# A change to a kernel

A Trainium2 kernel in Tile. Each change is traced through the code before it is run; then its result is given, and at the end why.

## The inputs

From the reference program:

~~~python
D_MODEL = 1024
BATCH = 1
SEQ = 1024
DEPTH = 2
GLA_HEADS = 4
GLA_DK = 64
GLA_DV = 128
GLA_GATE_RANK = 16
GLA_TAU = 16.0
GLA_CHUNK = 64
MLA_HEADS = 4
MLA_NOPE = 128
MLA_ROPE = 64
MLA_V = 128
MLA_Q_RANK = 256
MLA_KV_RANK = 128
ROPE_THETA = 10000.0
ATTN_BLOCK = 128
D_GLA = GLA_HEADS * GLA_DV
D_MLA = MLA_HEADS * MLA_V
D_MIX = D_GLA + D_MLA
D_FF = 4 * D_MODEL
N_MOD = 6
RMS_EPS = 1e-6
IN_SIZES = (GLA_HEADS * GLA_DK, GLA_HEADS * GLA_DK, D_GLA, D_GLA, GLA_GATE_RANK,
            MLA_Q_RANK, MLA_KV_RANK, MLA_ROPE)
D_IN = sum(IN_SIZES)
DEPTH_2 = 1
CHUNK = 64
EPS = 1e-6
D_MIX_2 = D_MODEL
HEAD_DIM = 64
A_WIDTH = 3 * D_MIX_2 // 8
A_HEADS = A_WIDTH // HEAD_DIM
A_BLOCK = 128
B_WIDTH = 3 * D_MIX_2 // 8
B_HEADS = B_WIDTH // HEAD_DIM
CONV_WIDTH = 4
LRU_C = 8.0
C_WIDTH = D_MIX_2 - A_WIDTH - B_WIDTH
C_GROUP_DIM = 16
C_GROUPS = C_WIDTH // C_GROUP_DIM
C_STATE = 64
OFF_A_U = 0
OFF_A_V = OFF_A_U + A_WIDTH
OFF_B_X = OFF_A_V + A_WIDTH
N_GROUPS = 4
TOP_K = 2
def setup_inputs(seed=0):
    out = dict(first_inputs(seed))
    for name, value in second_inputs(seed + 1).items():
        if name != "x":
            out[name + "_2"] = value
    return out
def setup_inputs(seed=0):
    import zlib
    import numpy as np
    out = dict(_drawn_inputs(seed))
    spreads = {}
    factors = {'gla_out_norm': 5.075,
     'q_a_norm': 8.0,
     'kv_a_norm': 7.131,
     'q_norm_nope': 8.0,
     'k_norm_nope': 8.0,
     'q_norm_rope': 8.0,
     'k_norm_rope': 8.0,
     'norm_mix_g_2': 4.18,
     'a_v_norm_g_2': 8.0,
     'a_spatial_b_2': 8.0,
     'b_conv_b_2': 4.822,
     'b_rg_b_2': 8.0,
     'b_ig_b_2': 8.0,
     'c_a_re_2': 8.0,
     'c_glu_b_2': 8.0,
     'mix_out_norm_g_2': 5.119,
     'norm_ffn_g_2': 4.619,
     'router_group_b_2': 7.712,
     'router_expert_b_2': 23.343,
     'final_norm_g_2': 8.302}
    for name, (base, spread) in spreads.items():
        noise = np.random.default_rng([zlib.crc32(name.encode()), seed]).standard_normal(out[name].shape)
        drawn = base * np.exp(spread * noise) if base else spread * noise
        out[name] = jnp.asarray(drawn.astype(out[name].dtype))
    for name, factor in factors.items():
        out[name] = (out[name] * factor).astype(out[name].dtype)
    return out
~~~

## The kernel

This version passes the check below. Parts that the changes do not touch are left out, as marked.

~~~python
import numpy as np
from contextlib import ExitStack
import concourse.bass as bass
import concourse.tile as tile
from concourse import mybir
F32 = mybir.dt.float32
F32R = mybir.dt.float32r
I32 = mybir.dt.int32
AF = mybir.ActivationFunctionType
OP = mybir.AluOpType
AX = mybir.AxisListType
PSUM = bass.MemoryType.PSUM
DRAM = bass.MemoryType.DRAM
D = 1024
S = 1024
HALF = 512
EPS = 1e-6
NT = 8
# ... lines 19 to 25 left out
GLA_LEVELS = (64, 32, 16, 8, 4, 2, 1)
def host_constants():
    p = np.arange(128)
    c = {}
    c["k_ident"] = np.eye(128, dtype=np.float32)
    lv = []
    for m in GLA_LEVELS:
# ... lines 33 to 48 stand in the diff
class Base:
    def __init__(self, nc, tc, ctx, I):
        self.nc, self.tc, self.ctx, self.I = nc, tc, ctx, I
        e = ctx.enter_context
        self.cp = e(tc.tile_pool(name="cp", bufs=1))
        self.sb = e(tc.tile_pool(name="sb", bufs=1))
        self.pp = e(tc.tile_pool(name="pp", bufs=1, space=PSUM))
        self.dr = e(tc.tile_pool(name="dr", bufs=1, space=DRAM))
        self.cnt = {"X": 8, "Y": 8, "Z": 8, "M": 8, "e": 1, "t2": 4, "tg": 7, "a2": 4, "rl": 3, "bt": 4, "wr": 2, "wh": 2, "wl": 2}
        self.pcnt = {"ps": 4, "pS": 3, "pO": 1}
        self.R = ("X", "Y", "Z", "M")
# ... lines 60 to 64 left out
    def pg(self, tag, shape=(128, 1024), dt=F32):
        return self.sb.tile(list(shape), dt, tag=tag, name=self.nm(tag), bufs=self.cnt[tag])
    def t2(self, tag="t2", shape=(128, 512), dt=F32):
        return self.pg(tag, shape, dt)
    def ps(self, tag="ps", shape=(128, 512), dt=F32):
        return self.pp.tile(list(shape), dt, tag=tag, name=self.nm(tag), bufs=self.pcnt[tag])
    def small(self, tag, shape, dt=F32, bufs=4):
        return self.sb.tile(list(shape), dt, tag=tag, name=self.nm(tag), bufs=bufs)
    def const(self, name, shape, dt=F32):
        return self.cp.tile(list(shape), dt, tag=name, name=name)
    def load_const(self, name, src, shape, dt=F32, eng=None):
        t = self.const(name, shape, dt)
        (eng or self.nc.scalar).dma_start(t, src)
        return t
    def mm(self, out, lhsT, rhs, start=True, stop=True):
        self.nc.tensor.matmul(out, lhsT, rhs, start=start, stop=stop)
    def mm3(self, out, terms):
        n = len(terms)
        for i, (wh, wl, xh, xl) in enumerate(terms):
# ... lines 84 to 92 left out
    def act(self, *a, **k):
# ... lines 94 to 97 left out
        with self.tc.issue_after(self.tab):
            r = self.nc.scalar.activation(*a, **k)
        self.tab_ins.append(r.ins)
        return r
    def split(self, src, hi, lo):
        self.nc.scalar.activation(hi, src, AF.Copy)
        self.nc.vector.tensor_sub(lo, src, hi)
    def wpage(self, pieces, a, b, eng=None):
        raw = self.pg("wr", (128, a, b))
        for sel, src in pieces:
            self.last_w = (eng or self.nc.sync).dma_start(sel(raw) if sel else raw, src)
        hi, lo = self.pg("wh", (128, a, b), F32R), self.pg("wl", (128, a, b), F32R)
        self.split(raw, hi, lo)
        return hi, lo
    def wcols(self, w, c0, n=128):
        k = w.shape[0] // 128
        return self.wpage([(None, w[:, c0:c0 + n].rearrange("(k p) c -> p k c", p=128))], k, n)
    def rinv(self, psum, n, out, u=None):
        nc = self.nc
        if u is not None:
            self.act(u, psum, AF.Ln, scale=1.0 / n, bias=self.eps)
            self.act(u, u, AF.Exp, scale=-0.5)
            nc.scalar.activation(out, u, AF.Square)
            nc.vector.scalar_tensor_tensor(out, psum, n * EPS, out, op0=OP.add, op1=OP.mult)
            nc.vector.tensor_scalar(out, out, -0.5 / n, 1.5, op0=OP.mult, op1=OP.add)
            nc.vector.tensor_mul(out, out, u)
            return
        self.act(out, psum, AF.Ln, scale=1.0 / n, bias=self.eps)
        self.act(out, out, AF.Exp, scale=-0.5)
# ... lines 127 to 133 stand in the diff
        nc.vector.memset(self.eps, EPS)
        self.one = self.ones[:, 0:1]
    def sigmoid_(self, out, x):
        self.act(out, x, AF.Exp, scale=-1.0)
        self.act(out, out, AF.Ln, bias=self.one)
        self.act(out, out, AF.Exp, scale=-1.0)
class Block1(Base):
    def setup_block1(self):
        nc = self.nc
        self.hmask = self.const("hmask", (128, 2))
        self.hbias = self.const("hbias", (128, 2))
        for a in range(2):
            for r in range(2):
# ... lines 147 to 194 stand in the diff
        for j in js:
            p = self.ps("pO")
            for q in range(2):
                c0 = j * 1024 + q * 512
                acc = self.t2("rl")
                for kk in range(8 // kn):
                    raw = self.pg(tags[kk % len(tags)], (128, kn, 512))
                    r0 = 128 * kn * kk
                    nc.sync.dma_start(raw, I["w_ada"][l, r0:r0 + 128 * kn, c0:c0 + 512].rearrange("(k p) c -> p k c", p=128))
                    for i in range(kn):
                        kt = kn * kk + i
                        c = self.cnd[:, kt:kt + 1]
                        if kt == 0:
                            nc.vector.tensor_scalar_mul(acc, raw[:, i, :], c)
                        else:
                            nc.vector.scalar_tensor_tensor(acc, raw[:, i, :], c, acc, op0=OP.mult, op1=OP.add)
                    yield
                for i in range(4):
                    self.mm(p[:, 4 * q + i:4 * q + i + 1], acc[:, 128 * i:128 * i + 128], self.one)
            m = mod[:, 8 * j:8 * j + 8]
# ... lines 215 to 245 stand in the diff
        if spill:
            nc.gpsimd.dma_start(self.xd[kt][:, hf * HALF:hf * HALF + HALF], x)
        if kt == 0:
            self.sq = [self.t2("bt")]
            nc.scalar.activation(self.sq[0], x, AF.Square)
            return
        sq = self.t2()
        nc.scalar.activation(sq, x, AF.Square)
        if kt < NT - 1:
# ... lines 255 to 283 stand in the diff
            self.h[hf].append((hi, lo))
    def adaptive(self, l, j):
        return lambda kt: self.modc(l, j + 1, kt), lambda kt: self.modc(l, j, kt)
    def rope_tables(self):
        nc, I = self.nc, self.I
        pi = self.pg("wl", dt=I32)
        nc.gpsimd.dma_start(pi, I["positions"].to_broadcast([128, 1024]))
        fr = self.load_const("freq", I["k_freq"], (128, 1), eng=nc.gpsimd)
        ang = self.pg("wl")
        nc.vector.tensor_copy(ang, pi)
        nc.vector.tensor_scalar_mul(ang, ang, fr)
        k = self.pg("wh")
        magic = 12582912.0
        nc.vector.tensor_scalar_mul(k, ang, float(np.float32(1.0 / (2 * np.pi))))
# ... lines 298 to 300 left out
        c2 = float(np.float32(np.round((2 * np.pi - c1) * 2 ** 22) / 2 ** 22))
        c3 = float(np.float32(2 * np.pi - c1 - c2))
        self.two_pi = (c1, c2, c3)
        for c in self.two_pi:
            nc.vector.scalar_tensor_tensor(ang, k, -c, ang, op0=OP.mult, op1=OP.add)
        pic = float(np.float32(3.1415925))
# ... lines 307 to 309 left out
        hs = [slice(0, HALF), slice(HALF, S)]
        hp = self.hp = self.const("hp", (128, 1))
        nc.vector.memset(hp, float(np.float32(np.pi / 2)))
# ... lines 313 to 317 left out
        self.snd = self.dr.tile([128, 1024], F32, tag="snd", name="snd")
        self.csd = self.dr.tile([128, 1024], F32, tag="csd", name="csd")
        self.rope_sc = sn, cs
        with self.tc.issue_after(last.ins):
            with self.tc.issue_after(self.silu_ins.ins):
                nc.scalar.preload_act_table_set("natural_log_exp_and_others")
    def proj(self, page, hf, p, m=128):
        wh, wl = page
        self.mm3(p, [(wh[:, kt, :m], wl[:, kt, :m], *self.h[hf][kt]) for kt in range(NT)])
# ... lines 327 to 334 left out
    def mixer(self, l, side=None):
        nc, I = self.nc, self.I
        X, H0, H1, W = self.R
        lc = self.lc[l]
        w = I["w_in"][l]
        HS = [slice(0, HALF), slice(HALF, S)]
        def aside(n):
            if side is not None:
# ... lines 343 to 361 stand in the diff
                nc.vector.tensor_copy(raw[i][hf], p)
                aside(1)
                yield
        gq = [self.pg(X) for _ in range(2)]
        gk = [self.pg(X) for _ in range(2)]
        ready = set()
        def qk_units(T):
            for dst, c00, sc in ((gq, 0, 0.125), (gk, 256, 1.0)):
                page = self.wcols(w, c00 + 128 * T)
                for hf in range(2):
                    p = self.ps()
                    self.proj(page, hf, p)
                    nc.scalar.activation(dst[T][:, HS[hf]], p, AF.Copy, scale=sc)
                    aside(1)
                    yield
            ready.add(("qk", T))
# ... lines 378 to 383 left out
        def norms(hf):
            for srcs, dh, dl, gain, n in (((raw[0][hf], raw[1][hf]), mqh, mql, lc["qa"], 256),
                                          ((raw[2][hf],), [mkh], [mkl], lc["kva"], 128)):
                p = self.ps("pS")
                for i, t in enumerate(srcs):
                    sq = self.t2()
                    nc.scalar.activation(sq, t, AF.Square)
                    self.mm(p, self.ones, sq, start=(i == 0), stop=(i == len(srcs) - 1))
# ... lines 392 to 397 left out
        def decays(hf):
            wg = self.t2("rl", (128, 256))
            nc.gpsimd.dma_start(wg[64:80], I["w_gate_up"][l])
            for T in range(2):
                p = self.ps("pS")
# ... lines 403 to 411 left out
                for c in range(4):
                    cc = slice(128 * c, 128 * c + 128)
# ... lines 414 to 417 left out
        def pe_units():
            ppe = self.wpage([(lambda r, k=k: r[:, k, :].rearrange("p (h c) -> p h c", c=64), wq[:, k, :, 128:192]) for k in range(2)], 2, 256)
            for hf in range(2):
                p = self.ps()
                self.mm(p, self.dup[0:64, :], tga[hf][0:64, :])
                nc.scalar.activation(kpe[:, HS[hf]], p, AF.Copy)
                for i in range(2):
                    cc = slice(128 * i, 128 * i + 128)
                    p = self.ps()
                    self.mm3(p, [(ppe[0][:, k, cc], ppe[1][:, k, cc], mqh[k][:, HS[hf]], mql[k][:, HS[hf]]) for k in range(2)])
                    nc.scalar.activation(qpe[i][:, HS[hf]], p, AF.Copy)
                yield
            ready.add("pe")
        def ropes():
            while "pe" not in ready:
                yield
            for hf in range(2):
                cs = self.t2("rl")
                sn = self.t2("rl")
                nc.gpsimd.dma_start(cs, self.csd[:, HS[hf]])
                nc.gpsimd.dma_start(sn, self.snd[:, HS[hf]])
                for page, gain in ((kpe, lc["kr"]), (qpe[0], lc["qr"]), (qpe[1], lc["qr"])):
                    t = page[:, HS[hf]]
                    u, r = self.t2(), self.t2()
                    nc.scalar.activation(u, t, AF.Square)
                    p = self.ps("pS")
                    self.mm(p, self.blk, u)
                    self.rinv(p, 64, r, u)
                    nc.vector.scalar_tensor_tensor(t, t, gain, r, op0=OP.mult, op1=OP.mult)
                    self.mm(p, self.rot, t)
                    nc.vector.tensor_mul(u, p, sn)
# ... lines 449 to 458 stand in the diff
        gv = [self.pg(X) for _ in range(4)]
        def gv_units(hf):
            accs = [self.ps() for _ in range(4)]
            for k2 in range(4):
                wh, wl = self.wpage([(None, w[k2 * 256:k2 * 256 + 256, 512:1024].rearrange("(k p) c -> p k c", p=128))], 2, 512)
                for i in range(4):
                    ts = slice(i * 128, i * 128 + 128)
                    for j in range(2):
                        kt = 2 * k2 + j
                        hi, lo = self.h[hf][kt]
                        self.mm(accs[i], hi[:, ts], wh[:, j, :], start=(kt == 0), stop=False)
                        self.mm(accs[i], hi[:, ts], wl[:, j, :], start=False, stop=False)
                        self.mm(accs[i], lo[:, ts], wh[:, j, :], start=False, stop=(kt == 7))
                aside(1)
                yield
            for i in range(4):
                t = hf * 4 + i
                nc.vector.tensor_copy(gv[t // 2][:, (t % 2) * 512:(t % 2) * 512 + 512], accs[i])
            ready.add(("gv", hf))
# ... lines 478 to 481 left out
        def gla_in(hf, T):
            while ("qk", T) not in ready:
                yield
            hs = HS[hf]
            b = bt[T][hf]
            q, k = gq[T][:, hs], gk[T][:, hs]
            qm = [self.t2("tg") for _ in range(2)]
# ... lines 489 to 491 left out
            for a in range(2):
                p = self.ps("pS")
                for c in range(4):
                    cc = slice(128 * c, 128 * c + 128)
# ... lines 496 to 499 left out
            for li, m in enumerate(GLA_LEVELS):
# ... lines 501 to 512 left out
                eng = nc.gpsimd if li % 2 else nc.vector
# ... lines 514 to 516 left out
                p = self.ps("pS")
                for c in range(4):
                    self.mm(p[:, 128 * c:128 * c + 128].rearrange("p (a t) -> p a t", a=2), P[:, 128 * c:128 * c + 128], Rq[:, :, 64 * c:64 * c + 64])
                for a in range(2):
                    dst = att[a].rearrange("p (c n u m) -> p c n u m", c=4, u=2, m=m)[:, :, :, 1, :]
                    src = p.rearrange("p (c a n m) -> p c a n m", c=4, a=2, m=m)[:, :, a, :, :]
# ... lines 523 to 525 left out
        def gla_out(hf, T):
# ... lines 527 to 540 left out
            pkd = self.ps("pS")
# ... lines 542 to 550 left out
            for cp in range(2):
                po = self.ps("pS" if cp else "pO")
                for c in (2 * cp, 2 * cp + 1):
                    t = hf * 4 + c
                    cc = slice(128 * c, 128 * c + 128)
# ... lines 556 to 561 left out
                        pst = self.ps("pS", (128, 128))
# ... lines 563 to 570 left out
                sq = self.t2("tg")
                nc.scalar.activation(sq, po, AF.Square)
                pss = self.ps("pS")
# ... lines 574 to 576 left out
                nc.vector.scalar_tensor_tensor(r, po, lc["go"], r, op0=OP.mult, op1=OP.mult)
# ... lines 578 to 581 left out
        def go_units():
            for e in range(4):
                page = self.wcols(w, 1024 + 128 * e)
# ... lines 585 to 611 left out
        def mla_steps():
# ... lines 613 to 627 left out
            def mla_up(head):
                qn = self.pg(H1)
                kn = self.pg(H1)
                ups[head] = qn, kn
                for hf in range(2):
                    for dst, gain, terms in (
# ... lines 634 to 638 left out
                        sq = self.t2()
# ... lines 640 to 649 left out
            def attn_a(head, qb):
                qn, kn = ups[head]
# ... lines 652 to 661 left out
                    p = self.ps("ps" if live[0] else "pS")
# ... lines 663 to 679 left out
            def attn_b(head, qb, state_):
                prs, st = state_
                if qb % 4 == 0:
                    outs[head] = self.ps("pS" if live[0] else "pO"), self.t2("t2" if live[0] else "tg")
# ... lines 684 to 697 left out
                nc.scalar.activation(on[:, oc], out[:, oc], AF.Copy, scale=st[:, 5:6])
                if qb % 4 == 3:
# ... lines 700 to 704 left out
                    for j in range(4):
                        nc.tensor.transpose(pt[:, 128 * j:128 * j + 128], on[:, 128 * j:128 * j + 128], self.ident)
                    self.split(pt, mh[i][:, HS[hf]], ml[i][:, HS[hf]])
            items = [(h, q) for h in range(4) for q in range(8)]
            gates = [(h, hf) for h in range(4) for hf in range(2)]
            queue = []
            for i, it in enumerate(items):
# ... lines 712 to 715 left out
                queue.append((*it, attn_a(*it)))
                while len(queue) > (LAG1 if live[0] else LAG2):
                    attn_b(*queue.pop(0))
                if not live[0] and i % 2 and gates:
                    gla_gate(*gates.pop(0))
                yield
            for q in queue:
                attn_b(*q)
            assert not live[0]
            for g in gates:
# ... lines 726 to 731 stand in the diff
        for hf in range(2):
# ... lines 733 to 739 stand in the diff
                self.x_done(ct, hf, False)
            self.norm_T(hf, *self.adaptive(l, 3))
    def norm_T(self, hf, s1, sh):
        nc = self.nc
        V, G, ACT = nc.vector, nc.gpsimd, nc.scalar
        hs = slice(hf * HALF, hf * HALF + HALF)
        p = self.ps("pS")
        for i, t in enumerate(self.sq):
            self.mm(p, self.ones, t, start=(i == 0), stop=(i == 1))
        r = self.t2()
        self.rinv(p, D, r)
        def normed(kt, tag):
            a = self.t2(tag)
            V.scalar_tensor_tensor(a, self.x[kt][:, hs], s1(kt), r, op0=OP.mult, op1=OP.mult)
            ACT.activation(a, a, AF.Identity, bias=sh(kt))
            return a
        def put(op, src, page, eng):
            if page:
                pg = self.pg(page, dt=F32R)
                hi, lo = pg[:, 0:HALF], pg[:, HALF:]
            else:
                n = 2 * len(self.B.get(op, ()))
                hi, lo = (self.t2("tg" if n + i < 7 else "a2", dt=F32R) for i in range(2))
            ACT.activation(hi, src, AF.Copy)
            eng.tensor_sub(lo, src, hi)
            self.B.setdefault(op, []).append((hi, lo))
        if hf == 0:
            self.B, self.f0 = {}, []
            for kt in range(NT):
# ... lines 769 to 785 left out
    def mlp(self, l, following, side=None, early=None):
        nc, I = self.nc, self.I
        V, G, ACT = nc.vector, nc.gpsimd, nc.scalar
        HS = [slice(0, HALF), slice(HALF, S)]
# ... lines 790 to 796 left out
        def page(srcs):
# ... lines 798 to 827 left out
        for u in range(NPRE + 1):
            if u < NPRE:
                raw = self.pg("wr", (128, 8, 128))
# ... lines 831 to 839 left out
        def seven(K, js, fin, m1=None):
# ... lines 841 to 843 left out
            s1, s2, s4 = (self.t2("a2", (128, n, 128)) for _ in range(3))
# ... lines 845 to 869 left out
        raws = 0
        for u in range(16):
            K = []
            for k in range(2):
                raw = self.pg(("wr", "wr", "e")[raws % 3], (128, 4, 256))
# ... lines 875 to 937 left out
        def plain(f0, A, W, hfs, last=False, then=None):
            nonlocal nps
            acts, n = [], len(A)
            for i in range(n):
                raw = self.pg(W)
# ... lines 943 to 948 left out
            for hs in hfs:
                for q in range(4):
                    wh, wl = self.wpage([(None, wd[128 * f0:128 * (f0 + n), 256 * q:256 * q + 256].rearrange("(k p) c -> p k c", p=128))], n, 256)
                    for ct in (2 * q, 2 * q + 1):
                        cc = slice(128 * (ct % 2), 128 * (ct % 2) + 128)
                        for hf in hs:
                            p = self.ps(("ps", "pS")[nps % 7 % 2])
# ... lines 956 to 967 left out
        for j1, d, js in sorted(units):
            ready(j1)
            K = []
            for t in range(2):
                raw = self.pg("wr", (128, len(js), 256))
# ... lines 973 to 985 left out
class Block2(Block1):
    def setup_block2(self):
        nc, I = self.nc, self.I
        g = nc.gpsimd
        d = self.c2 = {}
        col = lambda a, n: a.rearrange("(k p) -> p k", p=128)
        t = self.const("cols2", (128, 33))
        c = 0
        for n, s, k in (("nm", "norm_mix_g_2", 8), ("vg", "a_v_norm_g_2", 3), ("cb", "b_conv_b_2", 3),
                        ("rb", "b_rg_b_2", 3), ("ib", "b_ig_b_2", 3), ("lam", "b_lambda_2", 3),
                        ("mo", "mix_out_norm_g_2", 8), ("gb", "c_glu_b_2", 2)):
            d[n] = t[:, c:c + k]
            g.dma_start(d[n], I[s][0].rearrange("(k p) -> p k", p=128))
            c += k
        t = self.const("c2cw", (128, 3, 4))
        for k in range(4):
            g.dma_start(t[:, :, k], I["b_conv_w_2"][0, k].rearrange("(t p) -> p t", p=128))
        d["cw"] = t
        d["R"] = self.const("c2R", (128, 8))
        dd = self.s5d = {}
        for n in ("xr", "xi", "yr", "yi", "pc", "ps"):
            dd[n] = self.dr.tile([128, 8, 128], F32, tag="s5" + n, name="s5" + n)
        dd["k"] = self.dr.tile([16, 16, 240], F32, tag="s5k", name="s5k")
        dd["m"] = self.dr.tile([128, 16, 128], F32, tag="s5m", name="s5m")
    def norm2(self):
        return lambda kt: self.c2["nm"][:, kt:kt + 1], None
    def s5_prep(self):
        nc, I = self.nc, self.I
        V, G, ACT = nc.vector, nc.gpsimd, nc.scalar
        dq = nc.gpsimd
        W = self.t2("tg", (128, 64, 8))
# ... lines 1017 to 1034 left out
        for _ in range(3):
# ... lines 1036 to 1043 left out
        V.tensor_copy(self.c2["R"], En[:, 8, :])
# ... lines 1045 to 1083 left out
        qr, qi = new(), new()
# ... lines 1085 to 1106 left out
        ct = self.t2("tg", (128, 2, 8, 16))
# ... lines 1108 to 1114 left out
        p = self.ps("pO")
# ... lines 1116 to 1122 left out
        lv = lambda t, lo, T0: t[:, lo:lo + 8, T0:T0 + 4].rearrange("p n t -> p t n")[:, :, :, None].to_broadcast([128, 4, 8, 16])
        mid = lambda t, i, T0: t[:, i, T0:T0 + 4, :][:, :, None, :].to_broadcast([128, 4, 8, 16])
        yp = {}
        kps = [self.ps("pS", (32, 512)) for _ in range(2)]
# ... lines 1127 to 1138 left out
                p = self.ps("pO")
# ... lines 1140 to 1212 left out
        raw = [self.pg(self.R[3]) for _ in range(2)]
# ... lines 1214 to 1221 left out
                p = self.ps("pS")
# ... lines 1223 to 1234 left out
        nc, I = self.nc, self.I
# ... lines 1236 to 1245 left out
            p = self.ps("pS")
# ... lines 1247 to 1253 left out
        ub = [self.ps("pS") for _ in range(2)]
        for T in range(4):
# ... lines 1256 to 1260 left out
        vr, vi, t1, t2 = (self.t2("tg") for _ in range(4))
# ... lines 1262 to 1267 left out
        wr, wi = self.t2("tg"), self.t2("tg")
        for T in range(4):
# ... lines 1270 to 1275 left out
        dr, di = sr[:, :, 1:128], si[:, :, 1:128]
        G.memset(sr[:, :, 0:1], 0.0)
        G.memset(si[:, :, 0:1], 0.0)
        t1, t2 = self.t2("tg"), self.t2("tg")
# ... lines 1280 to 1290 left out
            p = self.ps("pS")
# ... lines 1292 to 1306 left out
            p = self.ps("pS")
# ... lines 1308 to 1318 left out
        nc, I = self.nc, self.I
# ... lines 1320 to 1322 left out
        for hf in range(2):
            hs = slice(HALF * hf, HALF * hf + HALF)
            for j in range(2):
                p = self.ps("pS")
# ... lines 1327 to 1333 left out
    def lru_prep(self):
# ... lines 1335 to 1337 left out
        W = self.const("c2lw", (128, 4, 3))
# ... lines 1339 to 1356 left out
        nc, I = self.nc, self.I
# ... lines 1358 to 1370 left out
            p = self.ps("pS")
# ... lines 1372 to 1404 left out
                    p = self.ps("pS")
# ... lines 1406 to 1431 left out
        ss = self.ps("pO")
# ... lines 1433 to 1440 left out
        hs = slice(HALF * hf, HALF * hf + HALF)
# ... lines 1442 to 1448 left out
            p = self.ps("pS")
# ... lines 1450 to 1459 left out
            p = self.ps("pS")
# ... lines 1461 to 1467 left out
        hs = slice(HALF * hf, HALF * hf + HALF)
        ss = self.ps("pS")
# ... lines 1470 to 1480 left out
    def mixer2(self):
        nc, I = self.nc, self.I
        V, G, ACT = nc.vector, nc.gpsimd, nc.scalar
        A, B, C, W = self.R
        w = I["w_in_2"][0]
        HS = [slice(0, HALF), slice(HALF, S)]
        GELU, LNEXP = "gelu_apprx_tanh_and_others", "natural_log_exp_and_others"
        def proj3(dst, c0, act, fn, hfs=(0, 1)):
# ... lines 1489 to 1538 left out
        def project(hf, after=lambda q: None):
# ... lines 1540 to 1575 left out
ORDER = (6, 0, 7, 2, 8, 3, 9, 10, 4, 11, 12, 5, 13, 14, 15, 1)
# ... lines 1577 to 1589 left out
class Block3(Block2):
    def setup_block3(self):
        nc, I = self.nc, self.I
# ... lines 1593 to 1601 left out
        nc, I = self.nc, self.I
# ... lines 1603 to 1606 left out
        self.before = pack[:, 0:128]
# ... lines 1608 to 1619 left out
        wr = self.wrt = pack[:, 160:320].rearrange("p (k e) -> p k e", e=20)
# ... lines 1621 to 1635 left out
        self.lt = self.ps("pO", (128, 8, 20))
# ... lines 1637 to 1642 left out
        hs = slice(HALF * hf, HALF * hf + HALF)
        if q == 0:
            self.rp = self.ps("pS")
        for kt in range(4 * q, 4 * q + 4):
# ... lines 1647 to 1653 left out
            p = self.ps("pS")
# ... lines 1655 to 1672 left out
    def moe_route(self):
        nc, I = self.nc, self.I
        V, G, ACT = nc.vector, nc.gpsimd, nc.scalar
        A, B, C, W = self.R
        keep = ("ga0", "ga1")
        scratch = []
        def sm(n, shape, dt=F32):
# ... lines 1680 to 1728 left out
        pc = self.ps("pS", (128, 512))
# ... lines 1730 to 1732 left out
        pp = self.ps("pS", (128, 512))
# ... lines 1734 to 1746 left out
        iota16, eye = iota[0:16, 0:16], self.ident[0:16, 0:16]
# ... lines 1748 to 1779 left out
        sf, blk, lane = sm("sf", (128, 16)), sm("blk", (128, 16)), sm("lane", (128, 16))
# ... lines 1781 to 1803 left out
        pe = self.ps("pS", (128, 512))
# ... lines 1805 to 1844 left out
    def gather_x(self, idx):
        nc = self.nc
        rows = self.pg("wr")
        self.last_gather = nc.gpsimd.indirect_dma_start(out=rows, out_offset=None, in_=self.hnd,
                                     in_offset=bass.IndirectOffsetOnAxis(ap=idx, axis=0))
        hi, lo = self.pg(self.R[2], (128, 8, 128), F32R), self.pg(self.R[2], (128, 8, 128), F32R)
        for q in range(2):
            p = self.ps("pO")
# ... lines 1853 to 1858 left out
    def weight(self, src, pool=False, after=None):
        nc = self.nc
        raw = self.pg(self.R[1], (128, 2, 512))
# ... lines 1862 to 1865 left out
        hi, lo = self.pg(self.R[0], (128, 2, 512), F32R), self.pg(self.R[0], (128, 2, 512), F32R)
# ... lines 1867 to 1869 left out
    def gate_up(self, ev, xs, pool=0, after=None):
        nc, I = self.nc, self.I
        n = len(xs)
        g = [self.ps("pS") for _ in range(n)]
        u = [self.ps() for _ in range(n)]
        for k2 in range(4):
            for name, acc in (("expert_w_gate_2", g), ("expert_w_up_2", u)):
                wh, wl = self.weight(I[name][0][bass.ds(ev, 1), 256 * k2:256 * k2 + 256, :], k2 < pool, after)
                for b in range(n):
                    xh, xl = xs[b]
# ... lines 1880 to 1884 left out
        hs = []
# ... lines 1886 to 1895 left out
            p = self.ps("pO")
# ... lines 1897 to 1902 left out
    def down(self, ev, ht, store):
        nc, I = self.nc, self.I
        for q in range(2):
            pages = [self.weight(I["expert_w_down_2"][0][bass.ds(ev, 1), 256 * k2:256 * k2 + 256, 512 * q:512 * q + 512]) for k2 in range(2)]
            for b, (hi, lo) in enumerate(ht):
                y = self.ps()
                for f in range(4):
                    wh, wl = pages[f // 2]
# ... lines 1911 to 1920 left out
    def moe_experts(self):
        nc, I = self.nc, self.I
# ... lines 1923 to 1930 left out
        xs, prev = gather(ORDER[0]), None
        first = self.last_gather.ins
        for n, r in enumerate(ORDER):
# ... lines 1934 to 1942 left out
            prev, xs = (r, ev, hs), coming
# ... lines 1944 to 1954 left out
    def moe_combine(self, out):
        nc, I = self.nc, self.I
# ... lines 1957 to 1961 left out
        for t in range(8):
            x = self.xt[t]
            for k in range(2):
                y = self.pg(self.R[1])
                G.indirect_dma_start(out=y, out_offset=None, in_=self.ysd,
                                     in_offset=bass.IndirectOffsetOnAxis(ap=self.slot[k][:, t:t + 1], axis=0))
                V.scalar_tensor_tensor(x, y, self.ga[k][:, t:t + 1], x, op0=OP.mult, op1=OP.add)
            sq = self.pg(self.R[2])
            first = ACT.activation(sq, x, AF.Square, accum_out=s[:, t:t + 1])
            if t == 0:
                self.tab_ins = [first.ins]
                self.table("natural_log_exp_and_others")
            c = slice(t, t + 1)
# ... lines 1975 to 1977 left out
            else:
                ACT.activation(x, x, AF.Copy, scale=r[:, c])
                G.tensor_mul(x, x, fg)
            nc.sync.dma_start(out[128 * t:128 * t + 128, :], x)
class Model(Block3):
# ... lines 1983 to 1985 left out
        self.moe_route()
        self.moe_experts()
        self.moe_overflow()
        self.moe_combine(out)
    def block1(self):
        self.setup_consts()
# ... lines 1992 to 2006 stand in the diff
    def side1(self):
        self.table("silu_and_others")
        yield from self.s5_prep()
        self.table("sigmoid_and_others")
        self.lru_prep()
        self.table("natural_log_exp_and_others")
# ... lines 2013 to 2022 stand in the diff
    I = {n: nc.dram_tensor(n, a.shape, mybir.dt.from_np(a.dtype), kind="ExternalInput").ap() for n, a in arrays.items()}
    out = nc.dram_tensor("out_0_dram", (1, S, D), F32, kind="ExternalOutput").ap()
    with tile.TileContext(nc, schedule_with_timeline_sim=True) as tc:
        with ExitStack() as ctx:
            Model(nc, tc, ctx, I).run(out[0])
    r = run_bass_kernel_spmd(nc, [arrays], core_ids=[0])
    return r.results[0]["out_0_dram"]
~~~

## The check

Each version is built for the chip and then run in the instruction-level simulator with its race detector on. The run must end, and the outputs must be finite and agree with the reference within bounds. A version can fail by a data race, a semaphore race, a deadlock, NaN or inf, wrong values, a read of memory that it has not written, or a refusal by the build. The simulator fills memory that was never written with NaN and refuses most reads of bytes that still belong to an earlier tile. Tile gives a tile its slot at its first write; tiles of one tag take their slots in the order in which the code first writes them, while other ready work may be reordered; a deadlock over slots is found when the kernel is built.

## Change 1, to the kernel above

~~~diff
--- before.py
+++ after.py
@@ -33,16 +33,16 @@
         up = np.arange(128)[np.arange(128) % (2 * m) >= m]
         same = (p[:, None] // (2 * m)) == (p[None, :] // (2 * m))
         lv.append((same & (p[:, None] % (2 * m) < m))[:, up])
-    c["k_levels"] = np.stack(lv, 1).astype(np.float32)
-    c["k_causal"] = np.where(p[None, :] <= p[:, None], 0.0, -1e30).astype(np.float32)
+    c["k_levels"] = np.stack(lv, 1).astype(np.int8)
+    causal = np.where(p[None, :] <= p[:, None], 0.0, -1e30)
     rot = np.zeros((128, 128), np.float32)
     for b in range(2):
         for i in range(32):
             rot[64 * b + 32 + i, 64 * b + i] = -1.0
             rot[64 * b + i, 64 * b + 32 + i] = 1.0
-    c["k_rot"] = rot
-    c["k_dup"] = (p[:, None] % 64 == p[None, :] % 64).astype(np.float32)
-    c["k_blk"] = (p[:, None] // 64 == p[None, :] // 64).astype(np.float32)
+    dup = p[:, None] % 64 == p[None, :] % 64
+    blk = p[:, None] // 64 == p[None, :] // 64
+    c["k_sq"] = np.concatenate([np.eye(128), rot, dup, blk, causal], 1).astype(np.float32)
     inv = 10000.0 ** (-np.arange(0, 64, 2) / 64.0)
     c["k_freq"] = np.tile(inv, 4).astype(np.float32)[:, None]
     return c
@@ -127,7 +127,6 @@
     def setup_consts(self):
         nc = self.nc
         I = self.I
-        self.ident = self.load_const("ident", I["k_ident"], (128, 128))
         self.ones = self.const("ones", (128, 128))
         nc.vector.memset(self.ones, 1.0)
         self.eps = self.const("eps", (128, 1))
@@ -147,48 +146,28 @@
                 rs = slice(64 * r, 64 * r + 64)
                 nc.vector.memset(self.hmask[rs, a:a + 1], 1.0 if a == r else 0.0)
                 nc.vector.memset(self.hbias[rs, a:a + 1], 0.0 if a == r else -1e4)
-        self.xd = [self.dr.tile([128, 1024], F32, tag=f"xd{i}", name=f"xd{i}") for i in range(NT)]
+        self.xs = [self.dr.tile([128, 1024], F32, tag=f"xd{i}", name=f"xd{i}") for i in range(NT)]
         self.sgd = [self.dr.tile([128, 1024], F32, tag=f"sgd{i}", name=f"sgd{i}") for i in range(4)]
         self.god = [self.dr.tile([128, 1024], F32, tag=f"god{i}", name=f"god{i}") for i in range(4)]
         self.hd = [self.dr.tile([128, 1024], F32, tag=f"hd{i}", name=f"hd{i}") for i in range(32)]
-        self.lc = [{"mod": self.const(f"mod{l}", (128, 48))} for l in range(2)]
+        self.lc = []
+        for l in range(2):
+            d = {"mod": self.load_const(f"mod{l}", self.I["l_ada"][l], (128, 48))}
+            t = self.load_const(f"cols{l}", self.I["l_cols"][l], (128, 10))
+            for n, c, k in (("qa", 0, 2), ("kva", 2, 1), ("qn", 3, 1), ("kn", 4, 1), ("go", 5, 1), ("bg", 6, 2), ("qr", 8, 1), ("kr", 9, 1)):
+                d[n] = t[:, c:c + k]
+            self.lc.append(d)
     def load_block1(self):
-        nc, I = self.nc, self.I
-        g = nc.sync
-        for l, d in enumerate(self.lc):
-            t = self.const(f"cols{l}", (128, 10))
-            c = 0
-            for n, s, k in (("qa", "q_a_norm", 2), ("kva", "kv_a_norm", 1), ("qn", "q_norm_nope", 1), ("kn", "k_norm_nope", 1),
-                            ("go", "gla_out_norm", 1), ("bg", "b_gate", 2)):
-                d[n] = t[:, c:c + k]
-                g.dma_start(d[n], I[s][l].rearrange("(k p) -> p k", p=128))
-                c += k
-            for n, s in (("qr", "q_norm_rope"), ("kr", "k_norm_rope")):
-                d[n] = t[:, c:c + 1]
-                for i in range(2):
-                    g.dma_start(t[64 * i:64 * i + 64, c:c + 1], I[s][l].rearrange("(p k) -> p k", k=1))
-                c += 1
-        self.rot = self.load_const("rot", I["k_rot"], (128, 128), eng=g)
-        self.dup = self.load_const("dup", I["k_dup"], (128, 128), eng=g)
-        self.blk = self.load_const("blk", I["k_blk"], (128, 128), eng=g)
-        lv = self.t2("t2", (128, 7, 64))
-        g.dma_start(lv, I["k_levels"])
-        self.levels = self.const("levels", (128, 7, 64), mybir.dt.int8)
-        nc.vector.tensor_copy(self.levels, lv)
-        self.causal = self.load_const("causal", I["k_causal"], (128, 128), eng=g)
+        I = self.I
+        sq = self.load_const("sq", I["k_sq"], (128, 640), eng=self.nc.sync)
+        self.ident, self.rot, self.dup, self.blk, self.causal = (sq[:, 128 * i:128 * i + 128] for i in range(5))
+        self.levels = self.load_const("levels", I["k_levels"], (128, 7, 64), mybir.dt.int8, self.nc.sync)
     def cond(self):
         nc, I = self.nc, self.I
         c = self.const("c", (128, 8))
-        nc.scalar.dma_start(c, I["c"][0].rearrange("(k p) -> p k", p=128))
+        nc.scalar.dma_start(c, I["l_c"])
         self.cnd = self.const("cnd", (128, 8))
         self.silu_ins = nc.scalar.activation(self.cnd, c, AF.Silu)
-    def ada_bias(self, l):
-        nc = self.nc
-        br = self.t2("rl", (48, 128))
-        nc.scalar.dma_start(br, self.I["b_ada"][l].rearrange("(k p) -> k p", p=128))
-        p = self.ps("pO")
-        nc.tensor.transpose(p[:, 0:48], br, self.ident[0:48, 0:48])
-        nc.vector.tensor_copy(self.lc[l]["mod"], p[:, 0:48])
     def ada_steps(self, l, js, tags=("wr",), kn=2):
         nc, I = self.nc, self.I
         mod = self.lc[l]["mod"]
@@ -215,31 +194,52 @@
             nc.vector.scalar_tensor_tensor(m, p[:, 0:8], 1.0 if j in (1, 4) else 0.0, m, op0=OP.add, op1=OP.add)
     def modc(self, l, j, kt):
         return self.lc[l]["mod"][:, 8 * j + kt:8 * j + kt + 1]
-    def load_x(self):
+    def start(self):
         nc, I = self.nc, self.I
-        x = I["x"][0]
         self.x = [self.pg(self.R[0]) for _ in range(NT)]
-        for hf in range(2):
-            rows = []
+        self.xd = [I["l_x"][128 * kt:128 * kt + 128] for kt in range(NT)]
+        self.load_x(0)
+        self.raws = [[], []]
+        for q in range(2):
+            for j in range(2):
+                for kk in range(4):
+                    raw = self.pg(self.R[2 + q], (128, 2, 512))
+                    c0 = 1024 * j + 512 * q
+                    nc.sync.dma_start(raw, I["w_ada"][0, 256 * kk:256 * kk + 256, c0:c0 + 512].rearrange("(k p) c -> p k c", p=128))
+                    self.raws[q].append(raw)
+            self.low = [self.low_load(0, q, i) for i in range(2)] if q == 0 else self.low
+        self.load_x(1)
+        for kt in range(NT):
+            self.x_done(kt, 0, False, nc.gpsimd)
+        for dst, src in zip((self.snd, self.csd), self.rope_sc):
+            for i in range(2):
+                nc.gpsimd.dma_start(dst[:, HALF * i:HALF * i + HALF], src[i])
+    def load_x(self, hf):
+        hs = slice(hf * HALF, hf * HALF + HALF)
+        for kt in range(NT):
+            self.nc.sync.dma_start(self.x[kt][:, hs], self.xd[kt][:, hs])
+    def low_load(self, l, kh, i):
+        c0, n = ((0, 208), (208, 256))[i]
+        raw = self.pg("wr", (128, 4, n))
+        self.last_w = self.nc.sync.dma_start(raw, self.I["l_low"][l, 512 * kh:512 * kh + 512, c0:c0 + n].rearrange("(k p) c -> p k c", p=128))
+        return raw
+    def ada_first(self, q):
+        nc = self.nc
+        if q == 0:
+            self.adp = self.ps("pO")
+        mod = self.lc[0]["mod"]
+        for j in range(2):
+            acc = self.t2("rl")
+            for kt in range(8):
+                raw, c = self.raws[q][4 * j + kt // 2][:, kt % 2, :], self.cnd[:, kt:kt + 1]
+                if kt == 0:
+                    nc.vector.tensor_scalar_mul(acc, raw, c)
+                else:
+                    nc.vector.scalar_tensor_tensor(acc, raw, c, acc, op0=OP.mult, op1=OP.add)
             for i in range(4):
-                r = self.pg(self.R[3])
-                t = hf * 4 + i
-                nc.scalar.dma_start(r, x[t * 128:t * 128 + 128, :])
-                rows.append(r)
-            for kt in range(NT):
-                p = self.ps()
-                for i in range(4):
-                    nc.tensor.transpose(p[:, 128 * i:128 * i + 128], rows[i][:, kt * 128:kt * 128 + 128], self.ident)
-                dst = self.x[kt][:, hf * HALF:hf * HALF + HALF]
-                nc.scalar.activation(dst, p, AF.Copy)
-                self.x_done(kt, hf, False, nc.gpsimd)
-            self.norm_half(hf, *self.adaptive(0, 0))
-        with self.tc.issue_after(self.last_lo.ins):
-            for kt in range(NT):
-                nc.gpsimd.dma_start(self.xd[kt], self.x[kt])
-            for dst, src in zip((self.snd, self.csd), self.rope_sc):
-                for i in range(2):
-                    nc.gpsimd.dma_start(dst[:, HALF * i:HALF * i + HALF], src[i])
+                self.mm(self.adp[:, 8 * q + 4 * j + i:8 * q + 4 * j + i + 1], acc[:, 128 * i:128 * i + 128], self.one)
+            m = mod[:, 8 * j + 4 * q:8 * j + 4 * q + 4]
+            nc.vector.scalar_tensor_tensor(m, self.adp[:, 8 * q + 4 * j:8 * q + 4 * j + 4], float(j), m, op0=OP.add, op1=OP.add)
     def x_done(self, kt, hf, spill, eng=None):
         nc = self.nc
         x = self.x[kt][:, hf * HALF:hf * HALF + HALF]
@@ -255,29 +255,30 @@
             (eng or nc.vector).tensor_add(self.sq[0], self.sq[0], sq)
         else:
             self.sq.append(sq)
-    def norm_half(self, hf, s1, sh):
+    def norm_half(self, hf, s1, sh, kts=range(NT)):
         nc = self.nc
         hs = slice(hf * HALF, hf * HALF + HALF)
-        p = self.ps("pS")
-        for i, t in enumerate(self.sq):
-            self.mm(p, self.ones, t, start=(i == 0), stop=(i == 1))
-        r = self.t2()
-        self.rinv(p, D, r)
-        if hf == 0:
-            self.h = [None, None]
-        self.h[hf] = []
-        for kt in range(NT):
+        if kts[0] == 0:
+            p = self.ps("pS")
+            for i, t in enumerate(self.sq):
+                self.mm(p, self.ones, t, start=(i == 0), stop=(i == 1))
+            self.r = self.t2()
+            self.rinv(p, D, self.r)
+            if hf == 0:
+                self.h = [None, None]
+            self.h[hf] = []
+        for kt in kts:
             pg = self.pg(self.R[1 + hf], dt=F32R)
             hi, lo = pg[:, 0:HALF], pg[:, HALF:]
             a = self.t2()
-            nc.vector.scalar_tensor_tensor(a, self.x[kt][:, hs], s1(kt), r, op0=OP.mult, op1=OP.mult)
+            nc.vector.scalar_tensor_tensor(a, self.x[kt][:, hs], s1(kt), self.r, op0=OP.mult, op1=OP.mult)
             if sh is None:
                 nc.scalar.activation(hi, a, AF.Copy)
                 (nc.gpsimd if kt % 2 else nc.vector).tensor_sub(lo, a, hi)
             elif kt % 2:
                 nc.scalar.activation(a, a, AF.Identity, bias=sh(kt))
                 nc.scalar.activation(hi, a, AF.Copy)
-                self.last_lo = nc.gpsimd.tensor_sub(lo, a, hi)
+                nc.gpsimd.tensor_sub(lo, a, hi)
             else:
                 nc.scalar.activation(hi, a, AF.Identity, bias=sh(kt))
                 nc.vector.scalar_tensor_tensor(lo, a, sh(kt), hi, op0=OP.add, op1=OP.subtract)
@@ -343,19 +344,18 @@
                 for _ in range(n):
                     with self.tc.issue_after(self.last_w.ins):
                         next(side, None)
-        wk = w.rearrange("(k p) c -> p k c", p=128)
+        wlow = I["l_low"][l]
         tga = [None, None]
         raw = [[None, None] for _ in range(3)]
         def low_units(hf):
-            pa = self.wpage([(lambda r: r[:, :, 0:64], wk[:, :, 1936:2000]),
-                             (lambda r: r[:, :, 64:80], wk[:, :, 1536:1552])], 8, 80)
+            pa = self.wcols(wlow, 0, 80)
             p = self.ps()
             self.proj(pa, hf, p[0:80, :], 80)
             tga[hf] = self.t2("tg")
             nc.scalar.activation(tga[hf][0:80, :], p[0:80, :], AF.Copy)
             yield
-            for i, c0 in enumerate((1552, 1680, 1808)):
-                page = self.wcols(w, c0)
+            for i in range(3):
+                page = self.wcols(wlow, 80 + 128 * i)
                 p = self.ps()
                 self.proj(page, hf, p)
                 raw[i][hf] = self.t2("tg")
@@ -449,10 +449,38 @@
                     nc.gpsimd.tensor_mul(t, t, cs)
                     nc.gpsimd.tensor_add(t, t, u)
                     yield
-        for _ in low_units(0):
-            pass
+        def low_first():
+            accs = [self.ps() for _ in range(4)]
+            for kh in range(2):
+                pages = []
+                for i, r in enumerate(self.low if kh == 0 else [self.low_load(0, kh, i) for i in range(2)]):
+                    hi, lo = self.pg("wh", tuple(r.shape), F32R), self.pg("wl", tuple(r.shape), F32R)
+                    nc.scalar.activation(hi, r, AF.Copy)
+                    nc.gpsimd.tensor_sub(lo, r, hi)
+                    pages += [(hi, lo, 0, 80), (hi, lo, 80, 128)] if i == 0 else [(hi, lo, 0, 128), (hi, lo, 128, 128)]
+                self.ada_first(kh)
+                self.norm_half(0, *self.adaptive(0, 0), range(4 * kh, 4 * kh + 4))
+                for p, (hi, lo, c0, n) in zip(accs, pages):
+                    for k in range(4):
+                        xh, xl = self.h[0][4 * kh + k]
+                        cc = slice(c0, c0 + n)
+                        self.mm(p[:n], hi[:, k, cc], xh, start=(kh + k == 0), stop=False)
+                        self.mm(p[:n], hi[:, k, cc], xl, start=False, stop=False)
+                        self.mm(p[:n], lo[:, k, cc], xh, start=False, stop=(kh == 1 and k == 3))
+            for kt in range(NT):
+                self.x_done(kt, 1, False, nc.gpsimd)
+            self.norm_half(1, *self.adaptive(0, 0))
+            tga[0] = self.t2("tg")
+            nc.scalar.activation(tga[0][0:80, :], accs[0][0:80, :], AF.Copy)
+            for i in range(3):
+                raw[i][0] = self.t2("tg")
+                nc.vector.tensor_copy(raw[i][0], accs[i + 1])
         if l == 0:
+            low_first()
             self.load_block1()
+        else:
+            for _ in low_units(0):
+                pass
         chain = lambda *gs: (s for g in gs for s in g)
         self.weave((low_units(1), 1), (chain(norms(0), decays(0)), 1))
         self.weave((qk_units(0), 1), (chain(norms(1), decays(1)), 1))
@@ -726,6 +754,7 @@
                 gla_gate(*g)
         self.weave((chain(qk_units(1), gv_units(0), pe_units(), gv_units(1), go_units(), mla_steps()), NB_), (gla_steps(), NA), (ropes(), 1))
         aside(1000)
+        xd, self.xd = self.xd, self.xs
         self.x = [self.pg(H1) for _ in range(NT)]
         self.R = (H1, W, X, H0)
         mixed = [[(mh[k][:, HS[hf]], ml[k][:, HS[hf]]) for k in range(8)] for hf in range(2)]
@@ -733,7 +762,7 @@
             for ct in range(8):
                 wh, wl = self.wcols(I["w_out"][l], 128 * ct)
                 xo = self.t2("rl")
-                nc.gpsimd.dma_start(xo, self.xd[ct][:, HS[hf]])
+                nc.gpsimd.dma_start(xo, xd[ct][:, HS[hf]])
                 p = self.ps()
                 self.mm3(p, [(wh[:, k, :], wl[:, k, :], *mixed[hf][k]) for k in range(8)])
                 nc.vector.scalar_tensor_tensor(self.x[ct][:, HS[hf]], p, self.modc(l, 2, ct), xo, op0=OP.mult, op1=OP.add)
@@ -1992,15 +2021,10 @@
         self.setup_block1()
         self.cond()
         self.rope_tables()
-        self.ada_bias(0)
-        for _ in self.ada_steps(0, (0, 1), (self.R[1], self.R[2])):
-            pass
-        self.load_x()
+        self.start()
         self.mixer(0, self.ada_steps(0, range(2, 6)))
-        with self.tc.issue_after(self.last_lo.ins):
-            self.setup_block2()
+        self.setup_block2()
         self.setup_block3()
-        self.ada_bias(1)
         self.mlp(0, self.adaptive(1, 0), None, self.ada_steps(1, range(6), ("bt",), 1))
         self.mixer(1)
         self.mlp(1, self.norm2(), self.side1())
@@ -2013,10 +2037,22 @@
         yield
         yield from self.mixer2_load()
         yield from self.moe_load()
+def layout(a):
+    a = dict(a)
+    col = lambda v: v.reshape(-1, 128).T
+    both = lambda v: np.concatenate([v, v])[:, None]
+    a["l_x"] = a.pop("x")[0].T
+    a["l_c"] = col(a.pop("c")[0])
+    a["l_ada"] = np.stack([col(v) for v in a.pop("b_ada")])
+    names = ("q_a_norm", "kv_a_norm", "q_norm_nope", "k_norm_nope", "gla_out_norm", "b_gate")
+    a["l_cols"] = np.stack([np.concatenate([col(a[n][l]) for n in names] + [both(a[n][l]) for n in ("q_norm_rope", "k_norm_rope")], 1)
+                            for l in range(2)])
+    a["l_low"] = np.concatenate([a["w_in"][:, :, 1936:2000], a["w_in"][:, :, 1536:1936]], 2)
+    return {n: np.ascontiguousarray(v) for n, v in a.items()}
 def kernel(**inputs):
     import concourse.bacc as bacc
     from concourse.bass_utils import run_bass_kernel_spmd
-    arrays = {n: np.ascontiguousarray(a) for n, a in inputs.items()}
+    arrays = layout({n: np.asarray(a) for n, a in inputs.items()})
     for consts in (host_constants(), host_constants2(), host_constants3()):
         arrays.update({n: np.ascontiguousarray(a) for n, a in consts.items()})
     nc = bacc.Bacc("TRN2", target_bir_lowering=False, num_devices=1)
~~~

### Trace

1. The hunks, in order.
 - host_constants: `k_levels` becomes int8; five squares are joined into `k_sq` (128 by 640).
 - setup_consts: the early load of `ident` goes.
 - setup_block1: the DRAM tiles are renamed `xs`; `mod` and `cols` are loaded whole from `l_ada` and `l_cols`.
 - load_block1: two sync DMAs, with `ident` to `causal` as slices. cond reads `l_c`. ada_bias goes.
 - load_x becomes start, load_x(hf), low_load and ada_first: tags X, Z, M, wr, rl, bank tag pO.
 - norm_half takes `kts` and keeps `self.r`; `last_lo` goes.
 - mixer: low_units reads `l_low`; low_first uses four "ps" banks, "wh", "wl", "tg". `xd` is swapped for `xs` before the output projection.
 - block1 calls start; setup_block2 loses its issue_after.
 - layout rearranges the inputs on the host.

2. Host shapes. `k_levels` stacks seven (128, 64) masks on axis 1: (128, 7, 64), matching the int8 tile, so the DMA does not cast. `k_sq` concatenates float64, float32 and bool, then casts; -1e30 fits float32. Slice order is eye, rot, dup, blk, causal, the same as the unpacking.
 `l_cols` widths are 2+1+1+1+1+2+1+1 = 10. Starts 0, 2, 3, 4, 5, 6, 8, 9 equal the tuple in setup_block1. `both` stacks 64 values twice, as the two old DMAs did. `l_ada[l]` is 6144 values as (48,128).T: column 8j+kt holds bias chunk 1024j+128kt. These agree.

3. `l_low`: columns 0 to 63 are w_in 1936 to 1999, and 64 to 463 are w_in 1536 to 1935. By IN_SIZES, 1536 is the gate (16), 1552 the q rank (256), 1808 the kv rank (128), 1936 rope (64). So 0 to 79 is the old `pa` page, and 80, 208, 336 are the old 1552, 1680, 1808. low_load cuts (0,208) and (208,256); 208+256 = 464. The page list gives (0,80), (80,128), then (0,128), (128,128). Each is the right column group.

4. Are popped names still read? `x`, `c` and `b_ada` were read by load_x, cond and ada_bias, all replaced. `last_lo` was read only in the two removed issue_after lines among what is printed. Is `ident` read before it exists? Its early users were ada_bias and the transposes of load_x, both gone. load_block1 runs after `low_first()` and before the weaves that reach decays, ropes and the GLA steps. low_first itself uses only `ones` and `one`, memset in setup_consts. Closed by the order `low_first()` then `self.load_block1()`.

5. Page slots. start takes eight X pages for `x`, eight Z pages for raws[0] and eight M pages for raws[1]; each count is 8. norm_half(0) writes Y (R[1]). norm_half(1) writes Z (R[2]), needing raws[0] released: its last reader is ada_first(0), earlier in the code. M pages are last read in ada_first(1). Mixer pages of tag X need `self.x` released; the last reads are x_done(7,1) and norm_half(1), both in low_first before `gq` is written. No release is waited for by something ahead of it in order.

6. Tag "wr" has 2 slots: the two `self.low` tiles fill them. For kh=1, two more low_loads need them back; the readers are the Copy and tensor_sub of kh=0, both earlier. "wh" and "wl" have 2 each: the kh=1 pairs wait for the kh=0 matmuls. Those need h pages 0 to 3, which need ada_first(0), which needs raws[0] and `cnd`. The chain never needs a kh=1 page. Sizes: 4*256*4 = 4096 bytes, the ordinary page size; 4*208*4 = 3328 fits.

7. Small tags. `self.r` holds one of four "t2" slots from the first norm_half call to the second; `a` rotates through the other three. Between the calls only ada_first(1) runs ("rl", pO). In start, the last `sq` holds a t2 until the statistic matmul; the square adds are released in turn. Could x_done(0,1) overwrite `self.sq` too soon? It comes after norm_half(0, 0..3) has traced its matmuls on the old list. Closed.
 "tg": low_first allocates tga[0] and raw[0..2][0] in the old order. The tag of rope_sc is in left-out lines, but its last readers are now DMAs in start, ahead of those four.

8. ada_first by hand. raws index is 4j+kk with kk = kt//2, and the inner index kt%2 is row 256kk+128(kt%2) = 128kt. Columns start at 1024j+512q. For q=1, j=1, i=3: adp column 8+4+3 = 15, mod column 8+4+3 = 15. The vector update reads adp 12 to 15 and mod 12 to 15, adding float(1) for the scale and 0 for the shift, as the old constant for j=1 and j=0.
 Is the bank shared safely? Each matmul is a single group with start. The Trainium skill's PSUM page says first_mm clears bits and not data, so columns already written survive, and none accumulates later. PE writes against VectorE reads of this one tile are serialised by the framework's bank tracking. pO has one slot, and nothing in low_first asks for another before ada_first(1).

9. Are the modulation columns written before being read? norm_half(0, range(0,4)) reads modc columns 0 to 3 and 8 to 11, which ada_first(0) updates. range(4,8) reads 4 to 7 and 12 to 15, from ada_first(1). norm_half(1) follows both. The DMA of `mod` precedes them as the first write. Columns 16 up are left to ada_steps(0, range(2,6)).

10. low_first accumulation. `start=(kh + k == 0)` is true only at kh=0, k=0, on the first of three matmuls; kh=1, k=0 gives 1, false. stop is true at kh=1, k=3. Four groups stay open across both trips, but in four separate "ps" banks, and nothing else asks for "ps" meanwhile (norm_half uses "pS"). By the PSUM page a second first_mm harms only a group in its own bank and quadrants; ada_first's starts fall in pO and the norm's in pS. Group 0 writes 80 partitions and is read as `accs[0][0:80, :]`. h index 4kh+k against rows 512kh+128k agrees for k=3, kh=1: 7 and 896.
 GpSimd operands in tensor_sub are all SBUF; accs are evacuated by ScalarE and VectorE. Legal.

11. Residual. At l=0 `xd` is the input `l_x`, written by the host; the l_x slice is (128, 1024) in the layout of `x`. After the swap, self.xd is `xs`, the destination of any later spill in x_done. At l=1 `xd` is `xs`, the same tiles as before. Does anything read `xs` before a spill? The old start spilled original x there, but its only printed reader is the output projection of mixer 0, now on l_x. The spill call in mlp is in left-out lines. The condition for l=1 is unchanged.

12. Removed edges. `snd` and `csd` are still written in start, and ropes reads those tiles afterwards, so Tile orders them. setup_block2 writes its own constants; the dropped edge only placed its issue. `last_w` is set by low_load before any aside; ada_bias(1) is replaced by the early `mod1` load, and ada_steps(1) adds to it. wlow passes through wcols with shape[0] = 1024, k = 8, n = 80, as proj(…, 80) expects. Constants occupy the same 2560 bytes for the squares, so space does not grow there.

13. No fault was found. The riskiest new access is the four accumulators held open while the norm is finished in two halves; `start=(kh + k == 0)` with four separate banks closes it, and the slot chain of step 6 runs forward. What remains is left-out lines that might use a removed name such as `wk`. The forecast is a pass.

Verdict before the run: it passes the check (chance of passing: 87 in 100).

### Result

The version passed the check.

## Why change 1 passed

A near version produced NaN or inf:

~~~text
NonfiniteError: csd_167 has 65536 nan elements, 100%
~~~

From that version to this one:

~~~diff
--- before.py
+++ after.py
@@ -212,4 +212,7 @@
         for kt in range(NT):
             self.x_done(kt, 0, False, nc.gpsimd)
+        for dst, src in zip((self.snd, self.csd), self.rope_sc):
+            for i in range(2):
+                nc.gpsimd.dma_start(dst[:, HALF * i:HALF * i + HALF], src[i])
     def load_x(self, hf):
         hs = slice(hf * HALF, hf * HALF + HALF)
~~~

The change deletes the old `load_x` body, and with it the loop that copied the rope tables to DRAM. `rope_tables` only creates the tiles `self.snd` and `self.csd` and keeps the sources in `self.rope_sc`. The printed code contains one writer of these tiles, formerly at the end of `load_x` and now at the end of `start`:

`nc.gpsimd.dma_start(dst[:, HALF * i:HALF * i + HALF], src[i])`

With `i` = 0 and 1 it covers columns 0 to 511 and 512 to 1023 of both tiles. `ropes` later reads each half with `nc.gpsimd.dma_start(cs, self.csd[:, HS[hf]])` and the matching `snd` line. `block1` calls `self.start()` before `self.mixer(0, …)`, so the write is traced first and Tile orders the read behind it.

The near version lacks exactly that loop. Its message reports `csd` with 65536 NaN elements, 100%. One half is 128 × 512 = 65536 elements, the size of one read by `ropes`. The section on the check supplies the deciding rule: the simulator fills never-written memory with NaN. Likely the reported access is the load of `cs`; the message names the tile but not the instruction.

On a chip. No chip run of this version is shown, and a pass in the simulator leaves that open.

The trace in hindsight. The forecast was right. Step 12 decided it: "`snd` and `csd` are still written in start" names the write whose absence fails the near version, though step 13 ranked the four accumulators as riskier.

Step 7 is false in "Between the calls only ada_first(1) runs": between the two `norm_half(0, …)` calls stand also the kh=0 product matmuls, the kh=1 `low_load` calls and the `hi`/`lo` splits. None takes a "t2" slot, so the conclusion stands.

Step 4 is false in "low_first itself uses only `ones` and `one`": through `rinv` it also reads `self.eps`, and through `ada_first` and `norm_half` it reads `self.cnd` and `mod`. All of these are written before `self.mixer(0, …)`, and none comes from `load_block1`, so that conclusion stands too.

Steps 7 (tag of `rope_sc`), 11 (spill call in `mlp`) and 13 (possible use of `wk`) rested on left-out lines; the pass settles them for the simulator.

To carry over. When a change replaces a function that also carried unrelated copies, check that every DRAM tile those copies filled still has a writer over its full range before its first read, as with `snd` and `csd` here.
